# A change to a kernel

A Trainium2 kernel in Tile for eight cores. Each change is traced through the code before it is run; then its result is given, and at the end why.

## The inputs

From the reference program:

~~~python
D_MODEL = 1024
BATCH = 1
SEQ = 512
DEPTH = 1
D_MIX = D_MODEL
D_POOL = D_MIX // 2
D_CONV = D_MIX - D_POOL
POOL_WINDOWS = (2, 4, 8, 16)
N_POOL_GROUPS = len(POOL_WINDOWS)
POOL_GROUP_DIM = D_POOL // N_POOL_GROUPS
N_CONV_HEADS = 8
CONV_WIDTH = 3
D_IN_PROJ = D_POOL + 3 * D_CONV
N_EXPERTS = 32
TOP_K = 4
D_FF = D_MODEL
SWIGLU_LIMIT = 7.0
SWIGLU_ALPHA = 1.702
EXPERT_BLOCK = 128
PLE_DIM = 256
DEEPNORM_ALPHA = (2.0 * DEPTH) ** 0.25
DEEPNORM_BETA = (8.0 * DEPTH) ** -0.25
LN_EPS = 1e-5
kernel_name = "hybrid_pool_shortconv_moe_deepnorm"
_first_inputs = setup_float32
_narrow_inputs = setup_float32
~~~

The reference program's inputs, by name, type and shape, before any split over the cores:

~~~text
x: bfloat16 [1, 512, 1024]
p: bfloat16 [1, 1, 512, 256]
w_in: bfloat16 [1, 1024, 2048]
pool_mix: bfloat16 [1, 4, 128, 128]
pool_scale: bfloat16 [1, 512]
conv_w: bfloat16 [1, 3, 512]
w_out: bfloat16 [1, 1024, 1024]
ln1_g: bfloat16 [1, 1024]
ln1_b: bfloat16 [1, 1024]
router_w: bfloat16 [1, 1024, 32]
router_b: bfloat16 [1, 32]
w_gate_up: bfloat16 [1, 32, 1024, 2048]
b_gate_up: bfloat16 [1, 32, 2048]
w_down: bfloat16 [1, 32, 1024, 1024]
b_down: bfloat16 [1, 32, 1024]
ln2_g: bfloat16 [1, 1024]
ln2_b: bfloat16 [1, 1024]
ple_proj: bfloat16 [1, 256, 1024]
ple_gate_w: bfloat16 [1, 1024, 1024]
ple_gate_b: bfloat16 [1, 1024]
ln3_g: bfloat16 [1, 1024]
ln3_b: bfloat16 [1, 1024]
~~~

## The kernel

This version passes the check below.

~~~python
import numpy as np
import ml_dtypes
import concourse.bass as bass
import concourse.tile as tile
from concourse import mybir
BF = mybir.dt.bfloat16
F32 = mybir.dt.float32
ALU = mybir.AluOpType
ACTF = mybir.ActivationFunctionType
PSUM = bass.MemoryType.PSUM
SYNC = mybir.DependencyInfo(mybir.DependencyClass.Sync, mybir.DependencyReason.DATA)
AX = ("core_a", "core_b", "hbm")
ALPHA = 2.0 ** 0.25
S = 96
NE = 4
EPS = 1e-5
DEPTH = 5
NBX = 511 // S
def input_shard_spec():
    return {
        "w_gate_up": (None, AX, None, None),
        "b_gate_up": (None, AX, None),
        "w_down": (None, AX, None, None),
        "b_down": (None, AX, None),
    }
def _tables():
    bf = ml_dtypes.bfloat16
    ident = np.eye(128)
    t = np.arange(128)
    upper = (t[:, None] < t[None, :]).astype(np.float64)
    ones = np.ones((128, 128))
    sel = np.zeros((128, 4, 64))
    for p in range(128):
        for n in range(4):
            sel[p, n, n * 16 + p % 16] = 1.0
    avg = np.zeros((128, 128))
    for p in range(128):
        avg[p, p % 64] = 1.0 / 1024
        avg[p, p % 64 + 64] = 1.0 / 1024
    iota = np.broadcast_to(np.arange(S), (128, S))
    base = np.concatenate([ident, upper, ones, sel.reshape(128, 256), avg, iota], axis=1)
    pms = np.zeros((8, 128, 384))
    for r in range(8):
        w = (2, 4, 8, 16)[r // 2]
        pm = np.zeros((128, 3, 128))
        for tt in range(128):
            cnt = min(tt + 1, w)
            for k in range(w):
                if tt - k >= 0:
                    pm[tt - k, 0, tt] += 1.0 / cnt
                    pm[tt - k, 1, tt] += 1.0 / w
                else:
                    pm[tt - k + 128, 2, tt] += 1.0 / w
            pm[tt, 0, tt] -= 1.0
            pm[tt, 1, tt] -= 1.0
        pms[r] = pm.reshape(128, 384)
    return base.astype(bf), pms.astype(bf)
def kernel(tc, ins, outs):
    nc = tc.nc
    out = outs[0]
    cb_np, pm_np = _tables()
    cb_d = nc.inline_tensor(cb_np, name="cst_bf")
    pm_d = nc.inline_tensor(pm_np, name="cst_pool")
    x = ins["x"][0]
    w_in = ins["w_in"][0]
    w_out = ins["w_out"][0]
    wgu = ins["w_gate_up"][0]
    wdn = ins["w_down"][0]
    G8 = [list(range(8))]
    from contextlib import ExitStack
    with ExitStack() as st:
        wp = st.enter_context(tc.tile_pool(name="wring", bufs=12))
        cp = st.enter_context(tc.tile_pool(name="const", bufs=1))
        pp = st.enter_context(tc.tile_pool(name="psum", bufs=2, space=PSUM))
        recv1 = cp.tile([128, 4, 1024], BF, name="recv1")
        x1 = cp.tile([128, 2, 4, 512], BF, name="x1")
        gall = cp.tile([128, 4, 32], F32, name="gall")
        recv2 = cp.tile([128, 4, 1024], BF, name="recv2")
        every = cp.tile([128, 4, 1024], BF, name="every")
        cc = st.enter_context(tc.collective(
            replica_groups=G8, shared_outs=[recv1[:], x1[:], gall[:], recv2[:], every[:]], sems=8))
        sem = cc.sems
        pid = nc.partition_id()
        g = pid // 2
        chain = []
        def wdma(o, i):
            d = nc.sync.dma_start(out=o, in_=i)
            if len(chain) >= DEPTH:
                tc.add_manual_dep(d.ins, chain[-DEPTH].ins.name, SYNC, reason="throttle")
            chain.append(d)
            for _ in range(2 if len(chain) % 2 else 0):
                if pend:
                    nc.sync.dma_start(out=pend[0][0], in_=pend[0][1])
                    pend.pop(0)
            return d
        def after(i, *pre):
            for p_ in pre:
                tc.add_manual_dep(i.ins, p_.ins.name, SYNC, reason="order")
            return i
        stA = ExitStack()
        ap_ = stA.enter_context(tc.tile_pool(name="phaseA", bufs=1))
        xb = ap_.tile([128, 4, 1024], BF, name="xb")
        x_v = x.rearrange("(n p) d -> p n d", p=128)
        NCB = 768 + S
        cb = cp.tile([128, NCB], BF, name="cb")
        w_in_v = w_in.rearrange("(k p) (s c) -> p k s c", p=128, s=4)
        wi = {}
        for s_ in range(4):
            wi[s_] = ap_.tile([128, 8, 64], BF, name=f"wi{s_}")
        def wi_load(eng, s_):
            eng.dma_start(out=wi[s_][:], in_=w_in_v[:, :, s_, bass.ds(pid * 64, 64)])
        nc.scalar.dma_start(out=cb[:], in_=cb_d[:, :])
        nc.sync.dma_start(out=xb[:, 0:2], in_=x_v[:, 0:2])
        nc.sync.dma_start(out=xb[:, 2:4], in_=x_v[:, 2:4])
        wi_load(nc.scalar, 0)
        wi_load(nc.sync, 2)
        pm = ap_.tile([128, 3, 128], BF, name="pm")
        nc.scalar.dma_start(out=pm[:], in_=pm_d[bass.ds(pid, 1), :, :].squeeze(0).rearrange("p (i t) -> p i t", i=3))
        wi_load(nc.sync, 3)
        wi_load(nc.sync, 1)
        ident = cb[:, 0:128]
        upper = cb[:, 128:256]
        ones = cb[:, 256:384]
        vec1 = ap_.tile([4, 128], BF, name="vec1")
        cwv = ins["conv_w"][0][:, bass.ds(pid * 64, 64)]
        nc.gpsimd.dma_start(out=vec1[0:3, 0:64], in_=cwv)
        nc.gpsimd.dma_start(out=vec1[0:3, 64:128], in_=cwv)
        nc.gpsimd.dma_start(out=vec1[3:4, :], in_=ins["pool_scale"][:, bass.ds(g * 128, 128)])
        pmix = ap_.tile([64, 128], BF, name="pmix")
        nc.gpsimd.dma_start(out=pmix[:], in_=ins["pool_mix"][0].rearrange("g c d -> (g c) d")[bass.ds(pid * 64, 64), :])
        wo_p = ap_.tile([128, 1024], BF, name="wo_p")
        nc.sync.dma_start(out=wo_p[:], in_=w_out[bass.ds(g * 128, 128), :])
        wo_c = ap_.tile([128, 1024], BF, name="wo_c")
        for hh in range(2):
            nc.sync.dma_start(out=wo_c[64 * hh:64 * hh + 64, :], in_=w_out[bass.ds(pid * 64 + 512, 64), :])
        pend = []
        rw = ap_.tile([128, 8, 32], BF, name="rw")
        pend.append((rw[:], ins["router_w"][0].rearrange("(k p) e -> p k e", p=128)))
        vec = ap_.tile([80, 128], BF, name="vec")
        pend.append((vec[64:72, :], ins["ln1_g"][0].rearrange("(k c) -> k c", c=128)))
        pend.append((vec[72:80, :], ins["ln1_b"][0].rearrange("(k c) -> k c", c=128)))
        pend.append((vec[0:64, :], ins["b_gate_up"][0].rearrange("e (f c) -> (e f) c", c=128)))
        rb = ap_.tile([1, 32], BF, name="rb")
        pend.append((rb[:], ins["router_b"][:, :]))
        xo = cp.tile([128, 512], BF, name="xo")
        xo_v = x.rearrange("(n r j) d -> r n j d", n=4, r=8)
        for hh in range(2):
            pend.append((xo[64 * hh:64 * hh + 64, :], xo_v[bass.ds(pid, 1), :, :, 512 * hh:512 * hh + 512].squeeze(0)))
        bc = {}
        def bc_load(nm, pool=cp):
            t = pool.tile([128, 512], BF, name="bc_" + nm, bufs=1)
            bc[nm] = t
            return t[:], ins[nm][0].rearrange("(h f) -> h f", h=2).unsqueeze(1).to_broadcast([2, 64, 512])
        pend.append(bc_load("ln1_g"))
        pend.append(bc_load("ln1_b"))
        avgf = cp.tile([128, 128], F32, name="avgf")
        identf = cp.tile([128, 128], F32, name="identf")
        onesf = cp.tile([128, 64], F32, name="onesf")
        iota = cp.tile([128, S], F32, name="iota")
        mhalf = cp.tile([128, 1], F32, name="mhalf")
        nc.gpsimd.memset(onesf[:], 1.0)
        nc.gpsimd.memset(mhalf[:], -0.5)
        nc.gpsimd.tensor_copy(identf[:], ident)
        nc.gpsimd.tensor_copy(avgf[:], cb[:, 640:768])
        nc.gpsimd.tensor_scalar(iota[:], cb[:, 768:768 + S], -2000.0, None, ALU.add)
        gu_t, dn_t = {}, {}
        def load_gu(e, c):
            src = wgu[e].rearrange("(k p) (u f) -> p k u f", p=128, u=2)
            t = wp.tile([128, 8, 2, 256], BF, name="wch", tag="wch")
            gu_t[e, c] = t
            for u in range(2):
                for q in range(2):
                    wdma(t[:, 4 * q:4 * q + 4, u, :], src[:, 4 * q:4 * q + 4, u, 256 * c:256 * c + 256])
        def load_dn(e, d):
            src = wdn[e].rearrange("(f p) d -> p f d", p=128)
            t = wp.tile([128, 8, 512], BF, name="wch", tag="wch")
            dn_t[e, d] = t
            for q in range(4):
                wdma(t[:, 2 * q:2 * q + 2, :], src[:, 2 * q:2 * q + 2, 512 * d:512 * d + 512])
        for e in range(2):
            for c in range(4):
                load_gu(e, c)
            for d in range(2):
                load_dn(e, d)
        dumz = ap_.tile([128, 512], BF, name="dumz")
        nc.vector.memset(dumz[:], 0.0)
        wps = pp.tile([128, 512], F32, name="y", tag="y")
        for _ in range(8):
            nc.tensor.matmul(wps[:], dumz[:, 0:128], dumz[:], start=True, stop=True)
        xT = ap_.tile([128, 8, 514], BF, name="xT")
        nc.vector.memset(xT[:, :, 0:2], 0.0)
        for n in range(4):
            for q in range(2):
                ps = pp.tile([128, 4, 128], BF, name="tp", tag=("tp", "cmb")[q])
                for k in range(4):
                    kk = 4 * q + k
                    nc.tensor.transpose(ps[:, k, :], xb[:, n, 128 * kk:128 * kk + 128], ident)
                dst = xT[:, 4 * q:4 * q + 4, 2 + 128 * n:130 + 128 * n]
                if q == 0:
                    nc.vector.tensor_copy(dst, ps[:])
                else:
                    nc.scalar.copy(dst, ps[:])
        v_ps = pp.tile([128, 4, 64], F32, name="gu", tag="gu")
        for n in range(4):
            for k in range(8):
                vlast = nc.tensor.matmul(v_ps[:, n, :], xT[:, k, 2 + 128 * n:130 + 128 * n], wi[0][:, k, :], start=(k == 0), stop=(k == 7))
        ps = pp.tile([128, 4], BF, name="tp", tag="tp")
        after(nc.tensor.transpose(ps[:], vec1[:], ident[0:4, 0:4]), vlast)
        vc1 = ap_.tile([128, 4], F32, name="vc1")
        nc.vector.tensor_copy(vc1[:], ps[:])
        diag = ap_.tile([128, 3, 128], BF, name="diag")
        for q in range(3):
            nc.vector.tensor_scalar(diag[:, q, :], ident, vc1[:, q:q + 1], None, ALU.mult)
        v_sb = ap_.tile([128, 4, 64], BF, name="v_sb")
        nc.scalar.copy(v_sb[:], v_ps[:])
        def chan(dst, w, lo, cnt):
            for k in range(8):
                for hh in range(2):
                    nc.tensor.matmul(dst[64 * hh:64 * hh + 64, 0:cnt], w[:, k, :], xT[:, k, lo + 256 * hh:lo + 256 * hh + cnt], start=(k == 0), stop=(k == 7))
        c_ps = pp.tile([128, 258], F32, name="y", tag="y")
        chan(c_ps, wi[2], 0, 258)
        c_sb = ap_.tile([128, 258], F32, name="c_sb")
        nc.scalar.copy(c_sb[:], c_ps[:])
        d_ps = pp.tile([64, 4, 128], F32, name="cmb", tag="cmb")
        for n in range(4):
            nc.tensor.matmul(d_ps[:, n, :], v_sb[:, n, :], pm[:, min(n, 1), :], start=True, stop=(n == 0))
            if n:
                nc.tensor.matmul(d_ps[:, n, :], v_sb[:, n - 1, :], pm[:, 2, :], start=False, stop=True)
        vv_ps = pp.tile([128, 258], F32, name="y", tag="y")
        chan(vv_ps, wi[3], 0, 258)
        dT = ap_.tile([64, 4, 128], BF, name="dT")
        nc.scalar.copy(dT[:], d_ps[:])
        u_sb = ap_.tile([128, 258], BF, name="u_sb")
        nc.vector.tensor_mul(u_sb[:], vv_ps[:], c_sb[:])
        b_ps = pp.tile([128, 256], F32, name="gu", tag="gu")
        chan(b_ps, wi[1], 2, 256)
        yp_ps = pp.tile([128, 512], F32, name="cmb", tag="cmb")
        nc.tensor.matmul(yp_ps[:], pmix[:], dT[:].rearrange("c n t -> c (n t)"), start=True, stop=True)
        yP = ap_.tile([128, 512], BF, name="yP")
        nc.scalar.activation(yP[:], yp_ps[:], ACTF.Copy, scale=vc1[:, 3:4])
        cv_ps = pp.tile([128, 256], F32, name="tp", tag="tp")
        for k in range(3):
            nc.tensor.matmul(cv_ps[:], diag[:, k, :], u_sb[:, k:256 + k], start=(k == 0), stop=(k == 2))
        b_sb = ap_.tile([128, 256], F32, name="b_sb")
        nc.vector.tensor_copy(b_sb[:], b_ps[:])
        yC = ap_.tile([128, 256], BF, name="yC")
        nc.vector.tensor_mul(yC[:], cv_ps[:], b_sb[:])
        snd1 = ap_.tile([128, 2, 4, 512], BF, name="snd1")
        for d in range(2):
            sl = slice(512 * d, 512 * d + 512)
            for pr in range(2):
                two = []
                for hh in range(2):
                    n = pr + 2 * hh
                    ps = pp.tile([128, 512], F32, name="gu", tag=("gu", "y")[hh])
                    two.append((n, hh, ps))
                    nc.tensor.matmul(ps[:], yP[:, 128 * n:128 * n + 128], wo_p[:, sl], start=True, stop=False)
                for n, hh, ps in two:
                    nc.tensor.matmul(ps[:], yC[64 * hh:64 * hh + 64, 128 * pr:128 * pr + 128], wo_c[64 * hh:64 * hh + 64, sl], start=False, stop=True)
                for n, hh, ps in two:
                    if hh == 0:
                        nc.vector.tensor_copy(snd1[:, d, n, :], ps[:])
                    else:
                        nc.scalar.copy(snd1[:, d, n, :], ps[:])
            cc.remote_dma_broadcast_einops(recv1[:, :, sl], snd1[:, d], remote_sem=sem[d], rearrange="R (S j) n f -> S (R j) n f")
            cc.wait_inc(sem[d], 16, acquire=[recv1[:, :, sl]])
        ps = pp.tile([128, 80], BF, name="tp", tag="tp")
        nc.tensor.transpose(ps[:], vec[:], ident[0:80, 0:80])
        vcol = cp.tile([128, 80], F32, name="vcol")
        nc.vector.tensor_copy(vcol[:], ps[:])
        rwg = ap_.tile([128, 8, 32], F32, name="rwg")
        nc.vector.tensor_tensor(rwg[:], rw[:], vcol[:, 64:72].unsqueeze(2).to_broadcast([128, 8, 32]), ALU.mult)
        rwb = ap_.tile([128, 8, 32], F32, name="rwb")
        nc.vector.tensor_tensor(rwb[:], rw[:], vcol[:, 72:80].unsqueeze(2).to_broadcast([128, 8, 32]), ALU.mult)
        rbf = ap_.tile([1, 32], F32, name="rbf")
        nc.vector.tensor_copy(rbf[:], rb[:])
        cps = pp.tile([64, 2, 32], F32, name="tp", tag="tp")
        for k in range(8):
            nc.tensor.matmul(cps[:, 0, :], onesf[:, 0:64], rwg[:, k, :], start=(k == 0), stop=(k == 7))
        for k in range(8):
            nc.tensor.matmul(cps[:, 1, :], onesf[:, 0:64], rwb[:, k, :], start=(k == 0), stop=False)
        nc.tensor.matmul(cps[:, 1, :], onesf[0:1, 0:64], rbf[:], start=False, stop=True)
        c10 = ap_.tile([64, 2, 32], F32, name="c10")
        nc.vector.tensor_copy(c10[:], cps[:])
        dum = ap_.tile([64, 1], F32, name="dum")
        nc.scalar.activation(dum[:], c10[:, 0, 0:1], ACTF.Exp)
        def gather_own(recv):
            zp = pp.tile([128, 512], F32, name="cmb", tag="cmb")
            for hh in range(2):
                for n in range(4):
                    nc.tensor.matmul(zp[64 * hh:64 * hh + 64, :], cb[:, 384 + 64 * n:448 + 64 * n], recv[:, n, 512 * hh:512 * hh + 512], start=(n == 0), stop=(n == 3))
            return zp
        def zbuf(pool, nm):
            z = pool.tile([128, 513], F32, name=nm, bufs=1)
            nc.gpsimd.memset(z[:, 512:513], float(np.sqrt(512 * EPS)))
            return z
        def ln(pool, z, s2, gb, bb, outs_):
            nc.vector.tensor_scalar(s2[:, 2:3], s2[:, 0:1], -1.0, None, ALU.mult)
            sq = pool.tile([128, 513], BF, name="sq", tag="sq", bufs=1)
            nc.scalar.activation(sq[:], z[:], ACTF.Square, accum_out=s2[:, 1:2])
            mp = pp.tile([128, 3], F32, name="tp", tag="tp")
            mp_i = nc.tensor.matmul(mp[:], avgf[:], s2[:], start=True, stop=True)
            var = pool.tile([128, 1], F32, name="var", tag="var")
            nc.vector.tensor_scalar(var[:], mp[:, 0:1], mp[:, 2:3], mp[:, 1:2], ALU.mult, ALU.add)
            rstd = pool.tile([128, 1], F32, name="rstd", tag="rstd")
            nc.gpsimd.tensor_tensor(rstd[:], var[:], mhalf[:], ALU.pow)
            zg = pool.tile([128, 512], F32, name="zg", tag="zg", bufs=1)
            nc.vector.scalar_tensor_tensor(zg[:], z[:, 0:512], mp[:, 0:1], gb[:], ALU.subtract, ALU.mult)
            for o, cols in outs_:
                nc.vector.scalar_tensor_tensor(o[:, cols], zg[:, cols], rstd[:], bb[:, cols], ALU.mult, ALU.add)
            return mp, rstd, zg, mp_i
        lo, hi, full = slice(0, 256), slice(256, 512), slice(0, 512)
        def warm(cnt):
            wps = pp.tile([128, 512], F32, name="gu", tag="gu")
            for _ in range(cnt):
                nc.tensor.matmul(wps[:], cb[:, 0:128], cb[:, 0:512], start=True, stop=True)
        z = zbuf(ap_, "z")
        warm(8)
        zp = gather_own(recv1)
        s2 = cp.tile([128, 3], F32, name="s2a")
        nc.vector.scalar_tensor_tensor(z[:, 0:512], xo[:], ALPHA, zp[:], ALU.mult, ALU.add, accum_out=s2[:, 0:1])
        zT = []
        for q in range(2):
            ztp = pp.tile([128, 2, 128], F32, name="y", tag="y")
            for j in range(2):
                jj = 2 * q + j
                nc.tensor.transpose(ztp[:, j, :], z[:, 128 * jj:128 * jj + 128], identf[:])
            zTq = ap_.tile([128, 2, 128], F32, name=f"zT{q}")
            zT.append(zTq)
            nc.vector.tensor_copy(zTq[:], ztp[:])
        x1b = ap_.tile([128, 512], BF, name="x1b")
        x1f = cp.tile([128, 512], F32, name="x1f")
        ms, rstd, zg, _ = ln(ap_, z, s2, bc["ln1_g"], bc["ln1_b"], [])
        lp = pp.tile([64, 32], F32, name="gu", tag="gu")
        order = [0, 1, 4, 5, 2, 3, 6, 7]
        for k in order:
            nc.tensor.matmul(lp[:], zT[k % 4 // 2][:, k % 2, 64 * (k // 4):64 * (k // 4) + 64], rwg[:, k, :], start=(k == 0), stop=(k == 7))
        t1 = ap_.tile([64, 32], F32, name="t1")
        nc.vector.scalar_tensor_tensor(t1[:], c10[:, 0, :], ms[0:64, 2:3], lp[:], ALU.mult, ALU.add)
        lg = ap_.tile([64, 32], F32, name="lg")
        nc.vector.scalar_tensor_tensor(lg[:], t1[:], rstd[0:64, :], c10[:, 1, :], ALU.mult, ALU.add)
        mx = ap_.tile([64, 8], F32, name="mx")
        nc.vector.max(mx[:], lg[:])
        nm = ap_.tile([64, 1], F32, name="nm")
        nm_i = nc.vector.tensor_scalar(nm[:], mx[:, 0:1], -1.0, None, ALU.mult)
        ex = ap_.tile([64, 32], F32, name="ex")
        nc.scalar.activation(ex[:], lg[:], ACTF.Exp, bias=nm[:])
        dum2 = ap_.tile([64, 1], F32, name="dum2")
        nc.scalar.activation(dum2[:], ex[:, 0:1], ACTF.Sigmoid)
        after(nc.vector.scalar_tensor_tensor(x1b[:], zg[:], rstd[:], bc["ln1_b"][:], ALU.mult, ALU.add), nm_i)
        ssum = ap_.tile([64, 1], F32, name="ssum")
        exm = ap_.tile([64, 32], F32, name="exm")
        nc.vector.scalar_tensor_tensor(exm[:], lg[:], mx[:, 3:4], ex[:], ALU.is_ge, ALU.mult, accum_out=ssum[:])
        rs = ap_.tile([64, 1], F32, name="rs")
        nc.vector.reciprocal(rs[:], ssum[:])
        gown = ap_.tile([64, 32], F32, name="gown")
        gown_i = nc.vector.tensor_scalar(gown[:], exm[:], rs[:], None, ALU.mult)
        cc.remote_dma_broadcast_einops(gall[:], gown[:], remote_sem=sem[3], repeat="R (n j) f -> S (R j) n f", sizes={"n": 4})
        cc.remote_dma_broadcast_einops(x1[:], x1b[:], remote_sem=sem[2], repeat="R (h n j) f -> S (R j) h n f", sizes={"n": 4, "h": 2})
        cc.wait_inc(sem[3], 16, acquire=[gall[:]])
        cc.wait_inc(sem[2], 16, acquire=[x1[:]])
        vpid = nc.vector.partition_id()
        gl = cp.tile([128, 4, NE], F32, name="gl")
        nc.vector.tensor_copy(gl[:], gall[:, :, bass.ds(vpid * NE, NE)])
        ml = cp.tile([128, 4, NE], BF, name="ml")
        nc.vector.tensor_scalar(ml[:], gl[:], 0.0, None, ALU.is_gt)
        po_ps = pp.tile([128, 4, NE], F32, name="y", tag="y")
        for n in range(4):
            for i in range(n):
                nc.tensor.matmul(po_ps[:, n, :], ones, ml[:, i, :], start=(i == 0), stop=False)
            nc.tensor.matmul(po_ps[:, n, :], upper, ml[:, n, :], start=(n == 0), stop=True)
        tot_ps = pp.tile([128, NE], F32, name="gu", tag="gu")
        for n in range(4):
            po_last = nc.tensor.matmul(tot_ps[:], ones, ml[:, n, :], start=(n == 0), stop=(n == 3))
        wps = pp.tile([128, 512], F32, name="cmb", tag="cmb")
        for _ in range(5):
            after(nc.tensor.matmul(wps[:], cb[:, 0:128], cb[:, 0:512], start=True, stop=True), po_last)
        pm_ = cp.tile([128, 4, NE], F32, name="pm_")
        nc.vector.scalar_tensor_tensor(pm_[:], ml[:], -2000.0, po_ps[:], ALU.mult, ALU.add)
        Sd = cp.tile([128, NE, 4, S], BF, name="Sd")
        Gt = cp.tile([128, NE, 512], BF, name="Gt")
        def mk_Sd(dst, pos, *pre):
            after(nc.vector.tensor_tensor(dst, iota[:].unsqueeze(1).to_broadcast([128, 4, S]),
                                          pos.to_broadcast([128, 4, S]), ALU.is_equal), *pre)
        def mk_Gt(src, g_, dst, *pre):
            Sg = sp.tile([128, 4, S + 1], BF, name="Sg", tag="Sg")
            after(nc.vector.tensor_tensor(Sg[:, :, 0:S], src, g_.to_broadcast([128, 4, S]), ALU.mult), *pre)
            nc.vector.tensor_copy(Sg[:, :, S:S + 1], g_)
            ps = pp.tile([128, 4, 128], BF, name="tp", tag="tp")
            for n in range(4):
                nc.tensor.transpose(ps[0:S + 1, n, :], Sg[:, n, :], ident)
            nc.scalar.copy(dst[0:S + 1].rearrange("p (n t) -> p n t", n=4), ps[0:S + 1])
        mk_Sd(Sd[:, 0], pm_[:, :, 0:1])
        over = cp.tile([1, 2], F32, name="over")
        flag = cp.tile([1, 1], mybir.dt.int32, name="flag")
        thr = cp.tile([1, NBX], F32, name="thr")
        nc.gpsimd.tensor_scalar(thr[:], iota[0:1, 1:1 + NBX], 2000.0, float(S), ALU.add, ALU.mult)
        nc.vector.tensor_reduce(over[:, 0:1], tot_ps[0:1, :], mybir.AxisListType.X, ALU.max)
        hits = cp.tile([1, NBX], F32, name="hits")
        nc.vector.tensor_scalar(hits[:], thr[:], over[:, 0:1], 0.0, ALU.is_lt, ALU.add, accum_out=over[:, 1:2])
        nc.vector.tensor_copy(flag[:], over[:, 1:2])
        after(nc.vector.scalar_tensor_tensor(x1f[:], zg[:], rstd[:], bc["ln1_b"][:], ALU.mult, ALU.add), gown_i)
        stA.close()
        sp = st.enter_context(tc.tile_pool(name="phaseB", bufs=2, reuse_waits="tile"))
        ysb = sp.tile([128, NE, 1024], BF, name="ysb", bufs=1)
        nc.gpsimd.dma_start(out=ysb[S:S + 1, :, :], in_=ins["b_down"][:, :, :])
        for nm in ("ln2_g", "ln2_b", "ln3_g", "ln3_b"):
            o_, i_ = bc_load(nm, sp)
            nc.gpsimd.dma_start(out=o_, in_=i_)
        pgb = cp.tile([1, 1024], BF, name="pgb")
        nc.gpsimd.dma_start(out=pgb[:], in_=ins["ple_gate_b"][:, :])
        pown = cp.tile([64, 256], BF, name="pown")
        nc.gpsimd.dma_start(out=pown[:], in_=ins["p"][0, 0].rearrange("(n r j) d -> r n j d", n=4, r=8)[bass.ds(pid, 1)].squeeze(0))
        acc = sp.tile([128, 2, 4, 512], BF, name="acc", bufs=1)
        snd2 = sp.tile([128, 2, 4, 512], BF, name="snd2", bufs=1)
        nc.gpsimd.memset(acc[:], 0.0)
        def gather(src):
            xbT = sp.tile([128, 8, S], BF, name="xbT", tag="xbT")
            for q in range(2):
                ps = pp.tile([128, 4, S], F32, name="gu", tag="gu")
                for k in range(4):
                    for n in range(4):
                        nc.tensor.matmul(ps[:, k, :], x1[:, q, n, 128 * k:128 * k + 128], src[:, n, :], start=(n == 0), stop=(n == 3))
                if q == 0:
                    nc.scalar.copy(xbT[:, 0:4, :], ps[:])
                else:
                    ev = nc.vector.tensor_copy(xbT[:, 4:8, :], ps[:])
            return xbT, ev
        def swiglu(bias, c, wt, xbT, hT):
            bias = bias[:].rearrange("p (u f) -> p u f", u=2)
            ps = pp.tile([128, 2, 2, S], F32, name="gu", tag="gu")
            for u in range(2):
                for f in range(2):
                    for k in range(8):
                        nc.tensor.matmul(ps[:, u, f, :], wt[:, k, u, 128 * f:128 * f + 128], xbT[:, k, :], start=(k == 0), stop=(k == 7))
            tb = sp.tile([128, 2, 2, S], BF, name="tb", tag="tb")
            nc.vector.tensor_tensor(tb[:], ps[:], bias[:, :, 2 * c:2 * c + 2].unsqueeze(3).to_broadcast([128, 2, 2, S]), ALU.add)
            gt = sp.tile([128, 2, S], BF, name="gt", tag="gt")
            nc.vector.tensor_scalar(gt[:], tb[:, 0], 7.0, None, ALU.min)
            sg = sp.tile([128, 2, S], BF, name="sg", tag="sg")
            nc.scalar.activation(sg[:], gt[:], ACTF.Sigmoid, scale=1.702)
            ut = sp.tile([128, 2, S], BF, name="ut", tag="ut")
            nc.vector.tensor_scalar(ut[:], tb[:, 1], 7.0, -7.0, ALU.min, ALU.max)
            nc.vector.tensor_mul(gt[:], gt[:], sg[:])
            nc.vector.scalar_tensor_tensor(hT[:, 2 * c:2 * c + 2, :], ut[:], 1.0, gt[:], ALU.add, ALU.mult)
        def down(hT, wt, dst):
            ps = pp.tile([128, 512], F32, name="y", tag="y")
            for f in range(8):
                nc.tensor.matmul(ps[0:S, :], hT[:, f, :], wt[:, f, :], start=(f == 0), stop=(f == 7))
            nc.scalar.copy(dst, ps[0:S, :])
        def overflow():
            rv = nc.values_load(flag[:], min_val=0, max_val=NBX, skip_runtime_bounds_check_because="a sum of NBX comparisons")
            with tc.If(rv != 0):
                pos2 = sp.tile([128, 4, NE], F32, name="pos2", bufs=1)
                nc.vector.tensor_copy(pos2[:], pm_[:])
                with tc.For_i(0, rv, 1):
                    nc.vector.tensor_scalar(pos2[:], pos2[:], float(-S), None, ALU.add)
                    stg = snd2[:].rearrange("p d n f -> p (d n f)")
                    with tc.For_i(0, NE, 1) as e:
                        one = bass.ds(e, 1)
                        pe = sp.tile([128, 4, 1], F32, name="pe", bufs=1)
                        nc.vector.tensor_copy(pe[:], pos2[:, :, one])
                        ge = sp.tile([128, 4, 1], F32, name="ge", bufs=1)
                        nc.vector.tensor_copy(ge[:], gl[:, :, one])
                        be = sp.tile([128, 16], F32, name="be", bufs=1)
                        nc.vector.tensor_copy(be[:], vcol[:, bass.ds(16 * e, 16)])
                        Sd2 = sp.tile([128, 4, S], BF, name="Sd2", bufs=1)
                        Gt2 = sp.tile([128, 512], BF, name="Gt2", bufs=1)
                        y2 = sp.tile([128, 1024], BF, name="y2", bufs=1)
                        mk_Sd(Sd2[:], pe[:])
                        mk_Gt(Sd2[:], ge[:], Gt2)
                        xbT, _ = gather(Sd2)
                        hT = sp.tile([128, 8, S], BF, name="hT", tag="hT")
                        src = wgu[one].squeeze(0).rearrange("(k p) (u f) -> p k u f", p=128, u=2)
                        gus = stg.rearrange("p (k u f) -> p k u f", k=8, u=2)
                        for c in range(4):
                            for u in range(2):
                                nc.gpsimd.dma_start(out=gus[:, :, u, :], in_=src[:, :, u, 256 * c:256 * c + 256])
                            swiglu(be, c, gus, xbT, hT)
                        dns = stg.rearrange("p (f d) -> p f d", f=8)
                        for d in range(2):
                            nc.gpsimd.dma_start(out=dns, in_=wdn[one].squeeze(0).rearrange("(f p) d -> p f d", p=128)[:, :, 512 * d:512 * d + 512])
                            down(hT, dns, y2[0:S, 512 * d:512 * d + 512])
                            for n in range(4):
                                ps = pp.tile([128, 512], F32, name="cmb", tag="cmb")
                                nc.tensor.matmul(ps[:], Gt2[0:S, 128 * n:128 * n + 128], y2[0:S, 512 * d:512 * d + 512], start=True, stop=True)
                                nc.vector.tensor_add(acc[:, d, n, :], ps[:], acc[:, d, n, :])
        def load_pg(q, *pre):
            t = wp.tile([128, 4, 1024], BF, name="wch", tag="wch")
            pg_t.append(t)
            for qq in range(2):
                after(wdma(t[:, 2 * qq:2 * qq + 2, :], pg_v[:, 4 * q + 2 * qq:4 * q + 2 * qq + 2, :]), *pre)
        def combine(es, d):
            sl = slice(512 * d, 512 * d + 512)
            last = es[-1] == NE - 1
            for n in range(4):
                ps = pp.tile([128, 512], F32, name="cmb", tag=("gu", "cmb")[n % 2] if last else "cmb")
                seq = [(Gt[0:S + 1, ee, 128 * n:128 * n + 128], ysb[0:S + 1, ee, sl]) for ee in es]
                if last and n % 2 == 0:
                    seq.insert(0, (ident, acc[:, d, n, :]))
                for i, (a_, b_) in enumerate(seq):
                    nc.tensor.matmul(ps[:], a_, b_, start=(i == 0), stop=(i == len(seq) - 1))
                if not last:
                    i_ = nc.vector.tensor_add(acc[:, d, n, :], ps[:], acc[:, d, n, :])
                elif n % 2 == 0:
                    i_ = nc.scalar.copy(snd2[:, d, n, :], ps[:])
                else:
                    i_ = nc.vector.tensor_add(snd2[:, d, n, :], ps[:], acc[:, d, n, :])
            return i_
        xbT, ev = gather(Sd[:, 0])
        for e in range(NE):
            hT = sp.tile([128, 8, S], BF, name="hT", tag="hT")
            if e < NE - 1:
                mk_Sd(Sd[:, e + 1], pm_[:, :, e + 1:e + 2], ev)
            mk_Gt(Sd[:, e], gl[:, :, e:e + 1], Gt[:, e], ev)
            for c in range(4):
                swiglu(vcol[:, 16 * e:16 * e + 16], c, gu_t[e, c], xbT, hT)
                if e == 3 and c < 2:
                    combine((0, 1, 2), c)
            if e < NE - 1:
                xbT, ev = gather(Sd[:, e + 1])
            for d in range(2):
                down(hT, dn_t[e, d], ysb[0:S, e, 512 * d:512 * d + 512])
                if e < NE - 1:
                    continue
                i_ = combine((3,), d)
                sl = slice(512 * d, 512 * d + 512)
                cc.remote_dma_broadcast_einops(recv2[:, :, sl], snd2[:, d], remote_sem=sem[4 + d], rearrange="R (S j) n f -> S (R j) n f")
                cc.wait_inc(sem[4 + d], 16, acquire=[recv2[:, :, sl]])
            if e == 0:
                overflow()
                for e in range(2, NE):
                    for c in range(4):
                        load_gu(e, c)
                    for d in range(2):
                        load_dn(e, d)
                pg_t = []
                pg_v = ins["ple_gate_w"][0].rearrange("(k p) d -> p k d", p=128)
                plep = wp.tile([128, 2, 1024], BF, name="wch", tag="wch")
                wdma(plep[:], ins["ple_proj"][0].rearrange("(k p) d -> p k d", p=128))
        load_pg(0)
        load_pg(1, i_)
        ps = pp.tile([128, 2, 64], BF, name="tp", tag="tp")
        for k in range(2):
            nc.tensor.transpose(ps[:, k, :], pown[:, 128 * k:128 * k + 128], ident[0:64, 0:64])
        pT = cp.tile([128, 2, 64], BF, name="pT")
        nc.vector.tensor_copy(pT[:], ps[:])
        ps = pp.tile([128, 512], F32, name="gu", tag="gu")
        for k in range(2):
            for hh in range(2):
                nc.tensor.matmul(ps[64 * hh:64 * hh + 64, :], pT[:, k, :], plep[:, k, 512 * hh:512 * hh + 512], start=(k == 0), stop=(k == 1))
        ple = sp.tile([128, 512], BF, name="ple", bufs=1)
        nc.vector.tensor_copy(ple[:], ps[:])
        gps = pp.tile([128, 512], F32, name="gu", tag="gu")
        for hh in range(2):
            nc.tensor.matmul(gps[64 * hh:64 * hh + 64, :], ones[0:1, 0:64], pgb[0:1, 512 * hh:512 * hh + 512], start=True, stop=False)
        z2 = zbuf(sp, "z2")
        zp = gather_own(recv2)
        s2b = sp.tile([128, 3], F32, name="s2b", bufs=1)
        nc.vector.scalar_tensor_tensor(z2[:, 0:512], x1f[:], ALPHA, zp[:], ALU.mult, ALU.add, accum_out=s2b[:, 0:1])
        x2b = sp.tile([128, 512], BF, name="x2b", bufs=1)
        x2f = sp.tile([128, 512], F32, name="x2f", bufs=1)
        *_, mp_i = ln(sp, z2, s2b, bc["ln2_g"], bc["ln2_b"], [(x2b, lo), (x2b, hi), (x2f, full)])
        wps = pp.tile([128, 512], F32, name="y", tag="y")
        for _ in range(6):
            after(nc.tensor.matmul(wps[:], cb[:, 0:128], cb[:, 0:512], start=True, stop=True), mp_i)
        x2T = sp.tile([128, 4, 128], BF, name="x2T", bufs=1)
        for q in range(2):
            ps = pp.tile([128, 2, 128], BF, name="tp", tag="tp")
            for j in range(2):
                jj = 2 * q + j
                nc.tensor.transpose(ps[:, j, :], x2b[:, 128 * jj:128 * jj + 128], ident)
            nc.scalar.copy(x2T[:, 2 * q:2 * q + 2, :], ps[:])
        order = [0, 1, 4, 5, 2, 3, 6, 7]
        for k in order:
            for hh in range(2):
                nc.tensor.matmul(gps[64 * hh:64 * hh + 64, :], x2T[:, k % 4, 64 * (k // 4):64 * (k // 4) + 64], pg_t[k // 4][:, k % 4, 512 * hh:512 * hh + 512], start=False, stop=(k == 7))
        sgm = sp.tile([128, 512], F32, name="sgm", bufs=1)
        for cols in (lo, hi):
            nc.scalar.activation(sgm[:, cols], gps[:, cols], ACTF.Sigmoid)
            nc.vector.tensor_mul(sgm[:, cols], sgm[:, cols], ple[:, cols])
        w3 = zbuf(sp, "w3")
        s2c = sp.tile([128, 3], F32, name="s2c", bufs=1)
        nc.vector.scalar_tensor_tensor(w3[:, 0:512], x2f[:], ALPHA, sgm[:], ALU.mult, ALU.add, accum_out=s2c[:, 0:1])
        o = sp.tile([128, 512], BF, name="o", bufs=1)
        ln(sp, w3, s2c, bc["ln3_g"], bc["ln3_b"], [(o, full)])
        o_v = out[0].rearrange("(n p) d -> p n d", p=128)
        for hh in range(2):
            sl = slice(512 * hh, 512 * hh + 512)
            cc.remote_dma_broadcast_einops(every[:, :, sl], o[64 * hh:64 * hh + 64, :], remote_sem=sem[6 + hh], repeat="R (n j) f -> S (R j) n f", sizes={"n": 4})
            cc.wait_inc(sem[6 + hh], 16, acquire=[every[:, :, sl]])
            (nc.sync, nc.scalar)[hh].dma_start(out=o_v[:, :, sl], in_=every[:, :, sl])
~~~

## The check

Each version is built for the chip and then run in the instruction-level simulator with its race detector on. The run must end, and the outputs must be finite and agree with the reference within bounds. A version can fail by a data race, a semaphore race, a deadlock, NaN or inf, wrong values, a read of memory that it has not written, or a refusal by the build. The simulator fills memory that was never written with NaN and refuses most reads of bytes that still belong to an earlier tile. Tile gives a tile its slot at its first write; tiles of one tag take their slots in the order in which the code first writes them, while other ready work may be reordered; a deadlock over slots is found when the kernel is built.

## Change 1, to the kernel above

~~~diff
--- before.py
+++ after.py
@@ -38,7 +38,7 @@
         avg[p, p % 64] = 1.0 / 1024
         avg[p, p % 64 + 64] = 1.0 / 1024
     iota = np.broadcast_to(np.arange(S), (128, S))
-    base = np.concatenate([ident, upper, ones, sel.reshape(128, 256), avg, iota], axis=1)
+    base = np.concatenate([upper, ones, sel.reshape(128, 256), avg, iota], axis=1)
     pms = np.zeros((8, 128, 384))
     for r in range(8):
         w = (2, 4, 8, 16)[r // 2]
@@ -54,11 +54,12 @@
             pm[tt, 0, tt] -= 1.0
             pm[tt, 1, tt] -= 1.0
         pms[r] = pm.reshape(128, 384)
-    return base.astype(bf), pms.astype(bf)
+    return ident.astype(bf), base.astype(bf), pms.astype(bf)
 def kernel(tc, ins, outs):
     nc = tc.nc
     out = outs[0]
-    cb_np, pm_np = _tables()
+    id_np, cb_np, pm_np = _tables()
+    id_d = nc.inline_tensor(id_np, name="cst_id")
     cb_d = nc.inline_tensor(cb_np, name="cst_bf")
     pm_d = nc.inline_tensor(pm_np, name="cst_pool")
     x = ins["x"][0]
@@ -78,16 +79,18 @@
         recv2 = cp.tile([128, 4, 1024], BF, name="recv2")
         every = cp.tile([128, 4, 1024], BF, name="every")
         cc = st.enter_context(tc.collective(
-            replica_groups=G8, shared_outs=[recv1[:], x1[:], gall[:], recv2[:], every[:]], sems=8))
+            replica_groups=G8, shared_outs=[recv1[:], x1[:], gall[:], recv2[:], every[:]], sems=9))
         sem = cc.sems
         pid = nc.partition_id()
         g = pid // 2
-        chain = []
+        chain, gate = [], []
         def wdma(o, i):
             d = nc.sync.dma_start(out=o, in_=i)
             if len(chain) >= DEPTH:
                 tc.add_manual_dep(d.ins, chain[-DEPTH].ins.name, SYNC, reason="throttle")
             chain.append(d)
+            if gate:
+                after(d, gate.pop())
             for _ in range(2 if len(chain) % 2 else 0):
                 if pend:
                     nc.sync.dma_start(out=pend[0][0], in_=pend[0][1])
@@ -101,7 +104,8 @@
         ap_ = stA.enter_context(tc.tile_pool(name="phaseA", bufs=1))
         xb = ap_.tile([128, 4, 1024], BF, name="xb")
         x_v = x.rearrange("(n p) d -> p n d", p=128)
-        NCB = 768 + S
+        NCB = 640 + S
+        ident_t = cp.tile([128, 128], BF, name="ident")
         cb = cp.tile([128, NCB], BF, name="cb")
         w_in_v = w_in.rearrange("(k p) (s c) -> p k s c", p=128, s=4)
         wi = {}
@@ -109,7 +113,7 @@
             wi[s_] = ap_.tile([128, 8, 64], BF, name=f"wi{s_}")
         def wi_load(eng, s_):
             eng.dma_start(out=wi[s_][:], in_=w_in_v[:, :, s_, bass.ds(pid * 64, 64)])
-        nc.scalar.dma_start(out=cb[:], in_=cb_d[:, :])
+        nc.scalar.dma_start(out=ident_t[:], in_=id_d[:, :])
         nc.sync.dma_start(out=xb[:, 0:2], in_=x_v[:, 0:2])
         nc.sync.dma_start(out=xb[:, 2:4], in_=x_v[:, 2:4])
         wi_load(nc.scalar, 0)
@@ -118,9 +122,9 @@
         nc.scalar.dma_start(out=pm[:], in_=pm_d[bass.ds(pid, 1), :, :].squeeze(0).rearrange("p (i t) -> p i t", i=3))
         wi_load(nc.sync, 3)
         wi_load(nc.sync, 1)
-        ident = cb[:, 0:128]
-        upper = cb[:, 128:256]
-        ones = cb[:, 256:384]
+        ident = ident_t[:]
+        upper = cb[:, 0:128]
+        ones = cb[:, 128:256]
         vec1 = ap_.tile([4, 128], BF, name="vec1")
         cwv = ins["conv_w"][0][:, bass.ds(pid * 64, 64)]
         nc.gpsimd.dma_start(out=vec1[0:3, 0:64], in_=cwv)
@@ -133,26 +137,22 @@
         wo_c = ap_.tile([128, 1024], BF, name="wo_c")
         for hh in range(2):
             nc.sync.dma_start(out=wo_c[64 * hh:64 * hh + 64, :], in_=w_out[bass.ds(pid * 64 + 512, 64), :])
-        pend = []
+        pend = [(cb[:], cb_d[:, :])]
         rw = ap_.tile([128, 8, 32], BF, name="rw")
         pend.append((rw[:], ins["router_w"][0].rearrange("(k p) e -> p k e", p=128)))
-        vec = ap_.tile([80, 128], BF, name="vec")
-        pend.append((vec[64:72, :], ins["ln1_g"][0].rearrange("(k c) -> k c", c=128)))
-        pend.append((vec[72:80, :], ins["ln1_b"][0].rearrange("(k c) -> k c", c=128)))
+        vec = ap_.tile([112, 128], BF, name="vec")
+        lnp = ("ln1_g", "ln1_b", "ln2_g", "ln2_b", "ln3_g", "ln3_b")
+        for i, nm in enumerate(lnp[:2]):
+            pend.append((vec[64 + 8 * i:72 + 8 * i, :], ins[nm][0].rearrange("(k c) -> k c", c=128)))
         pend.append((vec[0:64, :], ins["b_gate_up"][0].rearrange("e (f c) -> (e f) c", c=128)))
+        for i, nm in enumerate(lnp[2:], 2):
+            pend.append((vec[64 + 8 * i:72 + 8 * i, :], ins[nm][0].rearrange("(k c) -> k c", c=128)))
         rb = ap_.tile([1, 32], BF, name="rb")
         pend.append((rb[:], ins["router_b"][:, :]))
         xo = cp.tile([128, 512], BF, name="xo")
         xo_v = x.rearrange("(n r j) d -> r n j d", n=4, r=8)
         for hh in range(2):
             pend.append((xo[64 * hh:64 * hh + 64, :], xo_v[bass.ds(pid, 1), :, :, 512 * hh:512 * hh + 512].squeeze(0)))
-        bc = {}
-        def bc_load(nm, pool=cp):
-            t = pool.tile([128, 512], BF, name="bc_" + nm, bufs=1)
-            bc[nm] = t
-            return t[:], ins[nm][0].rearrange("(h f) -> h f", h=2).unsqueeze(1).to_broadcast([2, 64, 512])
-        pend.append(bc_load("ln1_g"))
-        pend.append(bc_load("ln1_b"))
         avgf = cp.tile([128, 128], F32, name="avgf")
         identf = cp.tile([128, 128], F32, name="identf")
         onesf = cp.tile([128, 64], F32, name="onesf")
@@ -161,8 +161,8 @@
         nc.gpsimd.memset(onesf[:], 1.0)
         nc.gpsimd.memset(mhalf[:], -0.5)
         nc.gpsimd.tensor_copy(identf[:], ident)
-        nc.gpsimd.tensor_copy(avgf[:], cb[:, 640:768])
-        nc.gpsimd.tensor_scalar(iota[:], cb[:, 768:768 + S], -2000.0, None, ALU.add)
+        nc.gpsimd.tensor_copy(avgf[:], cb[:, 512:640])
+        nc.gpsimd.tensor_scalar(iota[:], cb[:, 640:640 + S], -2000.0, None, ALU.add)
         gu_t, dn_t = {}, {}
         def load_gu(e, c):
             src = wgu[e].rearrange("(k p) (u f) -> p k u f", p=128, u=2)
@@ -170,18 +170,25 @@
             gu_t[e, c] = t
             for u in range(2):
                 for q in range(2):
-                    wdma(t[:, 4 * q:4 * q + 4, u, :], src[:, 4 * q:4 * q + 4, u, 256 * c:256 * c + 256])
+                    yield wdma(t[:, 4 * q:4 * q + 4, u, :], src[:, 4 * q:4 * q + 4, u, 256 * c:256 * c + 256])
         def load_dn(e, d):
             src = wdn[e].rearrange("(f p) d -> p f d", p=128)
             t = wp.tile([128, 8, 512], BF, name="wch", tag="wch")
             dn_t[e, d] = t
             for q in range(4):
-                wdma(t[:, 2 * q:2 * q + 2, :], src[:, 2 * q:2 * q + 2, 512 * d:512 * d + 512])
-        for e in range(2):
-            for c in range(4):
-                load_gu(e, c)
-            for d in range(2):
-                load_dn(e, d)
+                yield wdma(t[:, 2 * q:2 * q + 2, :], src[:, 2 * q:2 * q + 2, 512 * d:512 * d + 512])
+        def stream():
+            for e in range(2):
+                for c in range(4):
+                    yield from load_gu(e, c)
+                for d in range(2):
+                    yield from load_dn(e, d)
+        feed = stream()
+        def pieces(cnt, *pre):
+            gate.extend(pre)
+            for _ in range(cnt):
+                next(feed, None)
+        pieces(8)
         dumz = ap_.tile([128, 512], BF, name="dumz")
         nc.vector.memset(dumz[:], 0.0)
         wps = pp.tile([128, 512], F32, name="y", tag="y")
@@ -259,13 +266,14 @@
                     nc.tensor.matmul(ps[:], yC[64 * hh:64 * hh + 64, 128 * pr:128 * pr + 128], wo_c[64 * hh:64 * hh + 64, sl], start=False, stop=True)
                 for n, hh, ps in two:
                     if hh == 0:
-                        nc.vector.tensor_copy(snd1[:, d, n, :], ps[:])
+                        ev = nc.vector.tensor_copy(snd1[:, d, n, :], ps[:])
                     else:
                         nc.scalar.copy(snd1[:, d, n, :], ps[:])
             cc.remote_dma_broadcast_einops(recv1[:, :, sl], snd1[:, d], remote_sem=sem[d], rearrange="R (S j) n f -> S (R j) n f")
             cc.wait_inc(sem[d], 16, acquire=[recv1[:, :, sl]])
+            pieces((1, 10)[d], ev)
         ps = pp.tile([128, 80], BF, name="tp", tag="tp")
-        nc.tensor.transpose(ps[:], vec[:], ident[0:80, 0:80])
+        nc.tensor.transpose(ps[:], vec[0:80, :], ident[0:80, 0:80])
         vcol = cp.tile([128, 80], F32, name="vcol")
         nc.vector.tensor_copy(vcol[:], ps[:])
         rwg = ap_.tile([128, 8, 32], F32, name="rwg")
@@ -282,13 +290,28 @@
         nc.tensor.matmul(cps[:, 1, :], onesf[0:1, 0:64], rbf[:], start=False, stop=True)
         c10 = ap_.tile([64, 2, 32], F32, name="c10")
         nc.vector.tensor_copy(c10[:], cps[:])
+        bc = {}
+        for i, nm in enumerate(lnp):
+            t = cp.tile([128, 512], BF, name="bc_" + nm)
+            ps = pp.tile([128, 4, 128], F32, name="bcp", tag=("tp", "cmb")[i % 2])
+            for c in range(4):
+                for hh in range(2):
+                    k = 64 + 8 * i + 4 * hh + c
+                    nc.tensor.matmul(ps[64 * hh:64 * hh + 64, c, :], ident[0:112, k:k + 1].to_broadcast([112, 64]), vec[:], start=True, stop=True)
+            if i % 2:
+                nc.vector.tensor_copy(t[:], ps[:].rearrange("p c f -> p (c f)"))
+            else:
+                nc.scalar.copy(t[:], ps[:].rearrange("p c f -> p (c f)"))
+            bc[nm] = t
         dum = ap_.tile([64, 1], F32, name="dum")
         nc.scalar.activation(dum[:], c10[:, 0, 0:1], ACTF.Exp)
-        def gather_own(recv):
+        def gather_own(recv, between=None):
             zp = pp.tile([128, 512], F32, name="cmb", tag="cmb")
             for hh in range(2):
+                if hh and between:
+                    between()
                 for n in range(4):
-                    nc.tensor.matmul(zp[64 * hh:64 * hh + 64, :], cb[:, 384 + 64 * n:448 + 64 * n], recv[:, n, 512 * hh:512 * hh + 512], start=(n == 0), stop=(n == 3))
+                    nc.tensor.matmul(zp[64 * hh:64 * hh + 64, :], cb[:, 256 + 64 * n:320 + 64 * n], recv[:, n, 512 * hh:512 * hh + 512], start=(n == 0), stop=(n == 3))
             return zp
         def zbuf(pool, nm):
             z = pool.tile([128, 513], F32, name=nm, bufs=1)
@@ -310,10 +333,10 @@
                 nc.vector.scalar_tensor_tensor(o[:, cols], zg[:, cols], rstd[:], bb[:, cols], ALU.mult, ALU.add)
             return mp, rstd, zg, mp_i
         lo, hi, full = slice(0, 256), slice(256, 512), slice(0, 512)
-        def warm(cnt):
-            wps = pp.tile([128, 512], F32, name="gu", tag="gu")
+        def warm(cnt, *pre):
+            wps = pp.tile([128, 512], F32, name="y", tag="y")
             for _ in range(cnt):
-                nc.tensor.matmul(wps[:], cb[:, 0:128], cb[:, 0:512], start=True, stop=True)
+                after(nc.tensor.matmul(wps[:], cb[:, 0:128], cb[:, 0:512], start=True, stop=True), *pre)
         z = zbuf(ap_, "z")
         warm(8)
         zp = gather_own(recv1)
@@ -334,7 +357,8 @@
         lp = pp.tile([64, 32], F32, name="gu", tag="gu")
         order = [0, 1, 4, 5, 2, 3, 6, 7]
         for k in order:
-            nc.tensor.matmul(lp[:], zT[k % 4 // 2][:, k % 2, 64 * (k // 4):64 * (k // 4) + 64], rwg[:, k, :], start=(k == 0), stop=(k == 7))
+            lg_i = nc.tensor.matmul(lp[:], zT[k % 4 // 2][:, k % 2, 64 * (k // 4):64 * (k // 4) + 64], rwg[:, k, :], start=(k == 0), stop=(k == 7))
+        warm(12, lg_i)
         t1 = ap_.tile([64, 32], F32, name="t1")
         nc.vector.scalar_tensor_tensor(t1[:], c10[:, 0, :], ms[0:64, 2:3], lp[:], ALU.mult, ALU.add)
         lg = ap_.tile([64, 32], F32, name="lg")
@@ -356,9 +380,12 @@
         gown = ap_.tile([64, 32], F32, name="gown")
         gown_i = nc.vector.tensor_scalar(gown[:], exm[:], rs[:], None, ALU.mult)
         cc.remote_dma_broadcast_einops(gall[:], gown[:], remote_sem=sem[3], repeat="R (n j) f -> S (R j) n f", sizes={"n": 4})
-        cc.remote_dma_broadcast_einops(x1[:], x1b[:], remote_sem=sem[2], repeat="R (h n j) f -> S (R j) h n f", sizes={"n": 4, "h": 2})
+        for h, sm in enumerate((sem[2], sem[8])):
+            cc.remote_dma_broadcast_einops(x1[:, h], x1b[64 * h:64 * h + 64, :], remote_sem=sm, repeat="R (n j) f -> S (R j) n f", sizes={"n": 4})
         cc.wait_inc(sem[3], 16, acquire=[gall[:]])
-        cc.wait_inc(sem[2], 16, acquire=[x1[:]])
+        for h, sm in enumerate((sem[2], sem[8])):
+            cc.wait_inc(sm, 16, acquire=[x1[:, h]])
+        pieces(100, gown_i)
         vpid = nc.vector.partition_id()
         gl = cp.tile([128, 4, NE], F32, name="gl")
         nc.vector.tensor_copy(gl[:], gall[:, :, bass.ds(vpid * NE, NE)])
@@ -404,9 +431,6 @@
         sp = st.enter_context(tc.tile_pool(name="phaseB", bufs=2, reuse_waits="tile"))
         ysb = sp.tile([128, NE, 1024], BF, name="ysb", bufs=1)
         nc.gpsimd.dma_start(out=ysb[S:S + 1, :, :], in_=ins["b_down"][:, :, :])
-        for nm in ("ln2_g", "ln2_b", "ln3_g", "ln3_b"):
-            o_, i_ = bc_load(nm, sp)
-            nc.gpsimd.dma_start(out=o_, in_=i_)
         pgb = cp.tile([1, 1024], BF, name="pgb")
         nc.gpsimd.dma_start(out=pgb[:], in_=ins["ple_gate_b"][:, :])
         pown = cp.tile([64, 256], BF, name="pown")
@@ -531,9 +555,9 @@
                 overflow()
                 for e in range(2, NE):
                     for c in range(4):
-                        load_gu(e, c)
+                        list(load_gu(e, c))
                     for d in range(2):
-                        load_dn(e, d)
+                        list(load_dn(e, d))
                 pg_t = []
                 pg_v = ins["ple_gate_w"][0].rearrange("(k p) d -> p k d", p=128)
                 plep = wp.tile([128, 2, 1024], BF, name="wch", tag="wch")
@@ -555,7 +579,7 @@
         for hh in range(2):
             nc.tensor.matmul(gps[64 * hh:64 * hh + 64, :], ones[0:1, 0:64], pgb[0:1, 512 * hh:512 * hh + 512], start=True, stop=False)
         z2 = zbuf(sp, "z2")
-        zp = gather_own(recv2)
+        zp = gather_own(recv2, lambda: warm(6))
         s2b = sp.tile([128, 3], F32, name="s2b", bufs=1)
         nc.vector.scalar_tensor_tensor(z2[:, 0:512], x1f[:], ALPHA, zp[:], ALU.mult, ALU.add, accum_out=s2b[:, 0:1])
         x2b = sp.tile([128, 512], BF, name="x2b", bufs=1)
~~~

### Trace

1. The diff, hunk by hunk.
- `_tables`: `ident` leaves `base`, which is now upper, ones, sel, avg, iota; a third array and `id_d` appear.
- `sems=9`; `gate` is added, and `wdma` calls `after(d, gate.pop())`.
- `NCB = 640 + S` = 736; new `ident_t`; the scalar queue now loads `ident_t` instead of `cb`; `upper` and `ones` shift by 128.
- `pend = [(cb[:], cb_d[:, :])]`: the load of `cb` becomes a pending entry; `vec` grows to 112 rows; the `bc_load` entries go.
- The `avgf` and `iota` reads of `cb` shift by 128.
- `load_gu` and `load_dn` become generators, fed by `pieces(8)`, `pieces((1, 10)[d], ev)` and `pieces(100, gown_i)`.
- `bc` is built by matmuls into tags tp and cmb; six tiles in `cp`.
- `gather_own` gets `between`; `warm` moves to tag y and takes dependencies.
- The `x1` broadcast splits in two, on `sem[2]` and `sem[8]`.
- The gpsimd loads of four `bc` tiles are removed; experts 2 and 3 use `list(load_gu(e, c))`.

2. Columns of `cb`. upper is 0:128, ones 128:256, sel 256:512, avg 512:640, iota 640:736. The new reads are `cb[:, 0:128]`, `cb[:, 128:256]`, `cb[:, 256 + 64 * n:320 + 64 * n]` (n=3 ends at 512), `cb[:, 512:640]` and `cb[:, 640:640 + S]`. `warm` reads `cb[:, 0:512]`. Each index agrees with the table. `ident_t` has its own load from `id_d`, before `nc.gpsimd.tensor_copy(identf[:], ident)`. Both close.

3. Who writes `cb`, and when? The only writer left is the entry `pend = [(cb[:], cb_d[:, :])]`. Building that list issues no instruction; it only holds two access patterns. The DMA is created by `nc.sync.dma_start(out=pend[0][0], in_=pend[0][1])`, which stands inside `wdma`. `wdma` is called only from the two weight loaders, the `plep` load and `load_pg`.
The first of these to run is in `pieces(8)`, through `next(feed, None)`. With `chain` at length 1 the test `2 if len(chain) % 2 else 0` gives two pops, and the first is `cb`. So the write of `cb` is traced inside the first trip of `pieces(8)`.

4. Which reads of `cb` come earlier in the code? The order is: the `pend` list, the tiles `avgf` to `mhalf`, two memsets, `nc.gpsimd.tensor_copy(identf[:], ident)`, then `nc.gpsimd.tensor_copy(avgf[:], cb[:, 512:640])`, then `nc.gpsimd.tensor_scalar(iota[:], cb[:, 640:640 + S], -2000.0, None, ALU.add)`. Only after them come `gu_t, dn_t`, the generator definitions, `feed = stream()` and `pieces(8)`. The definitions and `stream()` run no body until `next`.
Is any `wdma` call between `pend` and the copy to `avgf`? The lines there are `pend.append` calls, tile declarations and gpsimd instructions; none calls `wdma`. So two instructions read `cb` before anything has written it.

5. Could the dependency tracking put the DMA first? Dependencies are taken from the access history as instructions are traced. When the copy to `avgf` is traced, `cb` has no writer, so no read-after-write edge exists. The later DMA, if anything, must wait for these reads as a write after a read. Reordering of ready work cannot rescue this, since the edge points the other way. A tile also gets its slot at its first write, so at the read `cb` has not even been given its bytes. In the earlier version `nc.scalar.dma_start(out=cb[:], in_=cb_d[:, :])` stood above both reads; its removal makes the fault.
The consequence would be NaN in `avgf` and `iota` if the read went through, but the read of unwritten memory itself comes before that.

6. The `pend` count. Entries: cb, rw, ln1_g, ln1_b, b_gate_up, four ln2/ln3 rows, rb, two `xo` halves, 12 in all. `pieces(8)` makes lengths 1 to 8, popping at 1, 3, 5, 7: 8 entries, through ln3_g. `pieces(1, ev)` gives length 9 and pops ln3_b and rb. `pieces(10, ev)` gives 10 to 19 and at 11 pops both `xo` halves. `vec`, `rb`, `rw` and `xo` are all read after that. This closes for every entry except `cb`.

7. The weight stream. Each of two experts yields 4·4 + 2·4 = 24 pieces, 48 in all; 8 + 1 + 10 = 19, and `pieces(100, gown_i)` takes the other 29 before `gu_t[0, 0]` is read. Twelve tiles fit `bufs=12`. Each `gate` entry is popped by the first `wdma` of its call, and `after` is defined before any call. `ev` is the last vector copy of the d pass, so the edge points backwards. No cycle.

8. The `bc` matmuls. Stationary `ident[0:112, k:k + 1].to_broadcast([112, 64])` selects row k of `vec`; k runs from 64 to 64 + 40 + 4 + 3 = 111, inside 112 rows. Output is [64,128] fp32 at partition 0 or 64; four column blocks make 2048 bytes, one bank. Every matmul is start and stop, so the cleared bits that the Trainium skill describes for a PSUM zero region harm no accumulation. `vec` rows 0 to 111 are all written, by step 6.

9. The split broadcast. `x1b[64 * h:64 * h + 64, :]` with n=4 gives j=16, landing as [128,4,512] in `x1[:, h]`. Each half has its own semaphore and its own `wait_inc` of 16; index 8 is inside 9. Closes.

10. Space, in bytes per partition: the ring 98304; `cp` about 56400 (shared tiles 33280, six `bc` 6144, `Sd` and `Gt` 7168, the rest small); phase A about 53800 (xb, snd1 and xT about 24600 of it). The sum is about 208500 against about 208 KiB. It fits, with rounding of the small tiles still inside the difference. The four `bc` tiles leave phase B, so that side does not grow in total.

11. `warm` inside `gather_own` uses tag y in its own bank while `zp` is in tag cmb, so the open halves are not touched. The first `warm(8)` comes after the `cb` load in code order. Closes.

12. One fault was found, and it is certain on every schedule: `avgf` and `iota` are computed from `cb` before the only DMA that fills it is issued. It is met near the start, at the first gpsimd instructions, ahead of any numeric result. The forecast is a read of never-written memory; a refusal while tracing an unwritten tile, or NaN, are the lesser alternatives for the same fault.

Verdict before the run: it reads memory that it has not written, or goes out of bounds (chance of passing: 3 in 100).

### Result

The version read memory that it had not written, or went out of bounds.

~~~text
concourse.bass_interp.WorkerFailure: Worker process crashed during simulation: 1 (exit code 1), 2 (exit code 1), 3 (exit code 1), 4 (exit code 1), 5 (exit code 1), 6 (exit code 1), 7 (exit code 1), 8 (exit code 1)
Worker 1 raised RuntimeError: Attempt to read data for sbuf tensor cb_123 (id: 13) accessed memory that's uninitialized
(The other workers' errors are in this exception's `raised`, and on stderr.)
~~~

## Trying a fix

Steps 4, 5 and 12 found this fault: the uninitialized sbuf tensor `cb_123` is the tile `cb`, read by the copies into `avgf` and `iota`. Both reads must follow its load inside `pieces(8)`; moving them there keeps the deferred load, unlike restoring the scalar one.

~~~diff
--- before.py
+++ after.py
@@ -162,6 +162,4 @@
         nc.gpsimd.memset(mhalf[:], -0.5)
         nc.gpsimd.tensor_copy(identf[:], ident)
-        nc.gpsimd.tensor_copy(avgf[:], cb[:, 512:640])
-        nc.gpsimd.tensor_scalar(iota[:], cb[:, 640:640 + S], -2000.0, None, ALU.add)
         gu_t, dn_t = {}, {}
         def load_gu(e, c):
@@ -190,4 +188,6 @@
                 next(feed, None)
         pieces(8)
+        nc.gpsimd.tensor_copy(avgf[:], cb[:, 512:640])
+        nc.gpsimd.tensor_scalar(iota[:], cb[:, 640:640 + S], -2000.0, None, ALU.add)
         dumz = ap_.tile([128, 512], BF, name="dumz")
         nc.vector.memset(dumz[:], 0.0)
~~~

The first `wdma` call traces the `cb` load, so both gpsimd reads now get a read-after-write edge; all other reads of `cb` already stand later. The load waits on no compute, so no cycle arises, and no tile or byte is added. The remaining risk is a fault hidden so far in the gated pieces, the 112-row broadcast matmuls or the split `x1` send. Counts and indices there close, so passing is likely. Chance of passing: 89 in 100.

The patched version passed the check.

The run confirms the cure, and no second fault showed; the patched version was not run on a chip. The two Pool reads now wait for the `cb` load that `wdma` issues, which is the order that they need and no more, and the deferred load is kept. Popping the `cb` entry by hand above the reads, and issuing its `dma_start` there, would also mend it.

## Why change 1 failed

Tile draws its edges from the accesses already traced, in code order, so a read traced before its tile's first write has no writer to wait for. This rule belongs to Tile. Before the change the scalar DMA of `cb` stood above both reads and protected them.

A chip would be harmed too (not run): by the code, `avgf` and `iota` would be computed from whatever `cb`'s bytes held before, and both feed later arithmetic.

The trace in hindsight. Steps 3 to 5 decided it, and they hold.

Step 12 is false in "at the first gpsimd instructions": four gpsimd DMAs, two memsets and the `identf` copy stand earlier in the code, so the `avgf` copy is the eighth.

The other counts hold: 12 pending entries, 8 popped in `pieces(8)`, 48 weight pieces split 19 and 29, and row 111 last. A recount of the space gives about 208400 bytes before padding, within about 100 of step 10's 208500.

The result settles the alternatives of step 12: the simulator refused the read, so it was neither a build refusal nor a NaN. The patched version keeps the piece counts, the `bc` matmuls and the split broadcast, and its pass agrees with steps 6 to 11 in finding no fault there.

To carry over. When a load is moved from a direct `dma_start` into a list drained by later calls, find the call that pops it and check that every read that needs the loaded bytes stands after that call in the code.
